# A change to a kernel

A Trainium2 kernel in Tile for eight cores. Each change is traced through the code before it is run; then its result is given, and at the end why.

## The inputs

From the reference program:

~~~python
D_MODEL = 1024
BATCH = 1
SEQ = 1024
DEPTH = 1
N_MEM = 256
RWKV_HEAD = 64
RWKV_WIDTH = D_MODEL
RWKV_HEADS = RWKV_WIDTH // RWKV_HEAD
DECAY_LORA = 64
AAA_LORA = 64
VRES_LORA = 32
RWKV_GN_EPS = 64e-5
CONV_WIDTH = D_MODEL
CONV_KERNEL = 31
LN_EPS = 1e-5
MEM_HEADS = 4
MEM_WIDTH = D_MODEL
MEM_HEAD_DIM = MEM_WIDTH // MEM_HEADS
N_BRANCH = 3
RMS_EPS = 1e-6
SHIFT_SIZES = (RWKV_WIDTH, RWKV_WIDTH, RWKV_WIDTH, DECAY_LORA, AAA_LORA)
REST_SIZES = (RWKV_WIDTH, 2 * CONV_WIDTH, CONV_WIDTH, MEM_WIDTH, MEM_WIDTH, N_BRANCH * D_MODEL)
RWKV_SHIFT = sum(SHIFT_SIZES)
N_IN = RWKV_SHIFT + sum(REST_SIZES)
kernel_name = "hybrid_rwkv7_conformer_memxattn_gated"
_first_inputs = setup_float32
_narrow_inputs = setup_float32
~~~

The reference program's inputs, by name, type and shape, before any split over the cores:

~~~text
x: bfloat16 [1, 1024, 1024]
mem: bfloat16 [1, 256, 1024]
g_norm: bfloat16 [1, 1024]
w_in: bfloat16 [1, 1024, 12416]
mu_shift: bfloat16 [1, 3200]
w0: bfloat16 [1, 1024]
w_decay_up: bfloat16 [1, 64, 1024]
a0: bfloat16 [1, 1024]
w_aaa_up: bfloat16 [1, 64, 1024]
k_k: bfloat16 [1, 1024]
k_a: bfloat16 [1, 1024]
r_k: bfloat16 [1, 16, 64]
gn_g: bfloat16 [1, 1024]
gn_b: bfloat16 [1, 1024]
w_proj_rwkv: bfloat16 [1, 1024, 1024]
w_vres_down: bfloat16 [0, 1024, 32]
mu_vres: bfloat16 [0, 32]
v0: bfloat16 [0, 1024]
w_vres_up: bfloat16 [0, 32, 1024]
b_glu: bfloat16 [1, 2048]
w_dw: bfloat16 [1, 31, 1024]
b_dw: bfloat16 [1, 1024]
ln_g: bfloat16 [1, 1024]
ln_b: bfloat16 [1, 1024]
w_proj_conv: bfloat16 [1, 1024, 1024]
b_proj_conv: bfloat16 [1, 1024]
g_mem_norm: bfloat16 [1, 1024]
w_mem_kv: bfloat16 [1, 1024, 2048]
w_proj_mem: bfloat16 [1, 1024, 1024]
w_out: bfloat16 [1, 1024, 1024]
g_final: bfloat16 [1024]
~~~

## The kernel

This version passes the check below. Parts that the changes do not touch are left out, as marked.

~~~python
import numpy as np
import ml_dtypes
import concourse.bass as bass
from concourse import mybir
BF = mybir.dt.bfloat16
F32 = mybir.dt.float32
I32 = mybir.dt.int32
ACTF = mybir.ActivationFunctionType
ALU = mybir.AluOpType
# ... lines 10 to 16 stand in the diff
    s["r_k"] = (None, C8, None)
    s["w_dw"] = (None, None, C8)
    s["w_decay_up"] = (None, None, C8)
    s["w_aaa_up"] = (None, None, C8)
    return s
def _constants():
    i = np.arange(128)
    p, t = i[:, None] % 64, np.arange(64)[None, :]
    cols = [np.eye(128)]
    cols += [-1.0 * (p < t), 1.0 * (p <= t)]
    cols += [1.0 * (p < t), 1.0 * (p <= t)]
    cols.append(1.0 * (p // 2 == t // 2))
    for b in (2, 4, 8, 16, 32):
        cols.append(1.0 * ((p // (2 * b) == t // (2 * b)) & (p // b != t // b)))
    cols += [1.0 * (p == t)] * 8
# ... lines 32 to 38 stand in the diff
    V, S, G, T, SP = nc.vector, nc.scalar, nc.gpsimd, nc.tensor, nc.sync
# ... lines 40 to 46 stand in the diff
        tc.tile_pool(name="wp", bufs=1) as PP,
        tc.tile_pool(name="tmp", bufs=2) as PT,
        tc.tile_pool(name="pmm", bufs=3, space=bass.MemoryType.PSUM) as PMM,
        tc.tile_pool(name="pwk", bufs=4, space=bass.MemoryType.PSUM) as PWK,
        tc.tile_pool(name="pst", bufs=1, space=bass.MemoryType.PSUM) as PST,
    ):
        def one(shape, dt, name):
            return P1.tile(shape, dt, name=name)
        PE_cm = tc.tile_pool(name="early", bufs=1)
        PE_ = PE_cm.__enter__()
        PA_cm = tc.tile_pool(name="earlya", bufs=1)
        PA = PA_cm.__enter__()
        def earlya(shape, dt, name):
            return PA.tile(shape, dt, name=name)
        def early(shape, dt, name):
            return PE_.tile(shape, dt, name=name)
        def f32t(name="f32"):
            return PT.tile([128, 520], F32, name=name, tag="f32", bufs=4)[:, 0:512]
        def bft(name="bft"):
            return PT.tile([128, 512], BF, name=name, tag="bft", bufs=4)
        def mm_ps(name="mm"):
            return PMM.tile([128, 512], F32, name=name, tag="mm")
        def wk_ps(name="wk"):
            return PWK.tile([128, 512], F32, name=name, tag="wk")
        def rsqrt(out, v, shape, tag, iters=2):
            t0 = PT.tile(shape, F32, name=f"nr{tag}")
            y = PT.tile(shape, F32, name=f"ny{tag}")
            V.tensor_scalar(t0[:].bitcast(I32), v.bitcast(I32), 1, None, op0=ALU.logical_shift_right)
            V.tensor_scalar(y[:].bitcast(I32), t0[:].bitcast(I32), -1.0, float(0x5F3759DF), op0=ALU.mult, op1=ALU.add)
            for it in range(iters):
                V.tensor_tensor(t0[:], y[:], y[:], op=ALU.mult)
                V.scalar_tensor_tensor(t0[:], t0[:], -0.5, v, op0=ALU.mult, op1=ALU.mult)
                V.scalar_tensor_tensor(out if it == iters - 1 else y[:], t0[:], 1.5, y[:], op0=ALU.add, op1=ALU.mult)
        cst = one([128, NCST], BF, "cst_sb")
        identt = one([128, 128], BF, "ident_sb")
        S.dma_start(out=identt[:], in_=cst_d[:, 0:128])
        ident = identt[:]
        mB = cst[:, 128:256]
        mK = cst[:, 256:384]
        m2 = cst[:, 384:448]
        moff = {b: cst[:, 448 + 64 * n:512 + 64 * n] for n, b in enumerate((2, 4, 8, 16, 32))}
        I8 = cst[:, 768:1280]
        blk64 = cst[:, 1280:1408]
        onesk = cst[:, 1408:1536]
# ... lines 91 to 103 stand in the diff
        def load_x(j):
            SP.dma_start(out=xall[:, j, :], in_=ins["x"][0, j * 128:(j + 1) * 128, :])
        w3 = ins["w_in"][0].rearrange("(k p) n -> p k n", p=128)
        def load_w(name, off, width=128, eng=SP, mult=128, idx=None):
            w = PW.tile([128, 8, width], BF, name=name, tag=f"w{width}", bufs=(6 if width == 128 else 2))
            eng.dma_start(out=w[:], in_=w3[:, :, bass.ds((pid if idx is None else idx) * mult + off, width)])
# ... lines 110 to 132 stand in the diff
        mTl = memx[:, 6144:8192].rearrange("p (a b) -> p a b", b=256)
        qT = memx[:, 4096:5120].rearrange("p (a b) -> p a b", b=512)
        qTl = memx[:, 5120:6144].rearrange("p (a b) -> p a b", b=512)
        pT = memx[:, 6144:7168].rearrange("p (a b) -> p a b", b=512)
# ... lines 137 to 168 stand in the diff
            row(38, ins["ln_b"][0].rearrange("(k p) -> k p", p=128))
            for i in range(8):
                n = 4 if i < 7 else 3
                G.dma_start(out=vrC[4 * i:4 * i + 4, 0:32 * n].rearrange("g (j c) -> g j c", c=32),
                            in_=ins["w_dw"][0, 4 * i:4 * i + n, :].rearrange("j (g c) -> g j c", c=32))
            ps = PMM.tile([128, 48], BF, name="vps", tag="mm")
            T.transpose(ps[:], vrB[:], ident[0:48, 0:48])
            V.tensor_copy(vecB[:], ps[:])
            ps = PMM.tile([128, 32], BF, name="vps", tag="mm")
# ... lines 178 to 213 stand in the diff
                V.scalar_tensor_tensor(dd[:, 1, :], ident, r1, dd[:, 0, :], op0=ALU.mult, op1=ALU.subtract)
                for q in range(2):
                    pt = PWK.tile([128, 4, 128], F32, name="xtp", tag="wk")
                    for k in range(4):
                        for z in range(2):
                            T.matmul(pt[:, k, :], xt[:, (q * 4 + k) * 128:(q * 4 + k + 1) * 128], dd[:, z, :], start=(z == 0), stop=(z == 1))
                    gb = vcol(gcol + 4 * q, 4).unsqueeze(2).to_broadcast([128, 4, 128])
                    mf = f32t("mf")
                    m3 = mf[:].rearrange("p (a b) -> p a b", a=4)
# ... lines 223 to 231 stand in the diff
                T.matmul(p[:], w[:, k, wsl], hT[:, k, half * 512:(half + 1) * 512], start=(k == 0), stop=(k == 7))
            return p
        full = slice(0, 128)
        sh = {}
        carry = {}
        def shifted(nm, w, half, mi):
            p = proj(w, full, half)
            if half == 0:
                sh[nm] = (early if nm == "v" else earlya)([128, 1024], BF, f"sh_{nm}")
                carry[nm] = one([128, 1], F32, f"cy_{nm}")
            o = sh[nm]
            q = f32t("shq")
            S.activation(q[:], p[:], ACTF.Copy, scale=vxc(mi))
            h0 = half * 512
            V.scalar_tensor_tensor(o[:, h0 + 1:h0 + 512], p[:, 0:511], vcol(mi), q[:, 1:512], op0=ALU.mult, op1=ALU.add)
# ... lines 247 to 249 left out
            else:
                V.scalar_tensor_tensor(o[:, h0:h0 + 1], carry[nm][:], vcol(mi), q[:, 0:1], op0=ALU.mult, op1=ALU.add)
        Pp = earlya([128, 16, 65], BF, "Pp")
        invP = earlya([128, 16, 64], BF, "invP")
        tha = {}
        emid = one([128, 16], F32, "emid")
        rho = one([128, 16], F32, "rho")
# ... lines 257 to 259 left out
        zer = early([128, 128], BF, "zer")
        V.memset(zer[:], 0.0)
        sps = PST.tile([128, 72], F32, name="sps", tag="st")
        def sep():
# ... lines 264 to 269 stand in the diff
            z = mm_ps()
            T.matmul(z[:], lora[0:64, :], tw[:], start=True, stop=True)
            th = f32t("thw")
            S.activation(th[:], z[:], ACTF.Tanh, bias=vxc(4), scale=0.5)
            z2 = mm_ps()
            T.matmul(z2[:], lora[64:128, :], sh["wa"][64:128, h0:h0 + 512], start=True, stop=True)
            tha[half] = f32t("tha")
            S.activation(tha[half][:], z2[:], ACTF.Tanh, bias=vxc(5), scale=0.5)
            V.tensor_scalar(th[:], th[:], -0.5 * EXPM05, -0.5 * EXPM05, op0=ALU.mult, op1=ALU.add)
            cum = f32t("cum")
            V.tensor_tensor_scan(cum[:], smask[:], th[:], 0.0, op0=ALU.mult, op1=ALU.add)
            cs = cum[:].rearrange("p (a b) -> p a b", b=64)
            mid = cs[:, :, 31:32]
            hh = slice(half * 8, half * 8 + 8)
            rel = PT.tile([128, 8, 65], F32, name="rel", tag="f32", bufs=4)
            V.tensor_tensor(rel[:, :, 1:65], cs, mid.to_broadcast([128, 8, 64]), op=ALU.subtract)
            V.tensor_scalar(rel[:, :, 0:1], mid, -1.0, None, op0=ALU.mult)
            S.activation(Pp[:, hh, :], rel[:], ACTF.Exp)
            S.activation(invP[:, hh, :], rel[:, :, 1:65], ACTF.Exp, scale=-1.0)
            S.activation(emid[:, hh].unsqueeze(2), mid, ACTF.Exp)
# ... lines 290 to 297 left out
        n2 = one([128, 16], F32, "n2")
        def b64(a):
            return a.rearrange("p (a b) -> p a b", b=64)
        def elementwise(half):
            hs = slice(half * 512, half * 512 + 512)
            ts = slice(half * 8, half * 8 + 8)
            r, k = sh["r"][:, hs], sh["k"][:, hs]
# ... lines 305 to 314 stand in the diff
            for h in range(2):
                sep()
                for j in range(8):
# ... lines 318 to 324 stand in the diff
            nn = PT.tile([128, 8], F32, name="nn", tag="nn")
            V.tensor_scalar(nn[:], sp[:], 1e-24, None, op0=ALU.max)
            V.reciprocal(n2[:, ts], nn[:])
            G.tensor_tensor(rk_p[:, hs], r, k2[:], op=ALU.mult)
        ABR = [early([128, 8, 2, 64], BF, f"ABR{a}") for a in range(2)]
        AKR = [early([128, 8, 2, 64], BF, f"AKR{a}") for a in range(2)]
        def a_mats(half, g):
# ... lines 332 to 344 left out
            V.tensor_tensor(AKR[half][:, g * 4:g * 4 + 4].rearrange("s j x t -> s j (x t)"), pk[:], mK.unsqueeze(1).to_broadcast([128, 4, 128]), op=ALU.mult)
        def time_major(half):
            ts = slice(half * 8, half * 8 + 8)
            pa = PWK.tile([128, 2, 8, 64], BF, name="tma", tag="wk")
            pb = PWK.tile([128, 2, 8, 64], BF, name="tmb", tag="wk")
            for h in range(2):
                sep()
                idq = ident[HS[h], 64 * h:64 * h + 64]
# ... lines 353 to 363 left out
            V.tensor_tensor(TMB[:, ts, :], pa[:, 1], n2[:, ts].unsqueeze(2).to_broadcast([128, 8, 64]), op=ALU.mult)
        WU = early([128, 16, 128], BF, "WU")
        GTd = early([128, 16, 128], BF, "GTd")
        G.memset(GTd[:], 0.0)
        PbL = {}
        for b in (2, 4, 8, 16, 32):
            PbL[b] = earlya([128, 512], BF, f"Pb{b}")
            G.tensor_copy(PbL[b][:], I8)
        Yf = {}
        def c8(a):
            return a.unsqueeze(1).to_broadcast([128, 8, 64])
        def inverse(half):
            ab = ABR[half][:, :, 0, :]
            L0 = PT.tile([128, 8, 64], BF, name="L0", tag="Lm", bufs=4)
# ... lines 378 to 381 left out
            def mk(b):
                Lb[b] = PT.tile([128, 8, 64], BF, name="Lb", tag="Lm", bufs=4)
                G.tensor_tensor(Lb[b][:], ab, c8(moff[b]), op=ALU.mult)
# ... lines 385 to 388 left out
            for h in range(2):
                sep()
                for j in range(8):
                    T.transpose(px[HS[h], j, :], Y[HS[h], j * 64:(j + 1) * 64], ident[HS[h], 64 * h:64 * h + 64])
            S.copy(X[:], px[:].rearrange("p a b -> p (a b)"))
            yield
            for b in (2, 4, 8, 16, 32):
# ... lines 396 to 421 left out
                yield
# ... lines 423 to 430 left out
        def solve(half):
            Y = Yf[half]
            pw = [PWK.tile([128, 4, 128], F32, name="pw", tag="wk") for _ in range(2)]
# ... lines 434 to 440 left out
        def chunk_mats(half):
            ts = slice(half * 8, half * 8 + 8)
# ... lines 443 to 445 left out
            T.matmul(pg[:].rearrange("p a b -> p (a b)"), ident, I8, start=True, stop=False, skip_group_check=True)
            for h in range(2):
                sep()
                for j in range(8):
                    J = half * 8 + j
                    T.matmul(pg[HS[h], j, :], WU[HS[h], J, 0:64], TMB[HS[h], J, :], start=False, stop=True, skip_group_check=True)
# ... lines 452 to 457 left out
            V.tensor_tensor(rho[:, half * 8:half * 8 + n].unsqueeze(2), Pp[:, half * 8:half * 8 + n, 64:65], emid[:, half * 8 + 1:half * 8 + n + 1].unsqueeze(2), op=ALU.mult)
            rD[half] = early([128, 8, 64], F32, f"rD{half}")
            V.tensor_tensor(rD[half][:, 0:n, :], pd[:, 0:n, :], rho[:, half * 8:half * 8 + n].unsqueeze(2).to_broadcast([128, n, 64]), op=ALU.mult)
            for h in range(2):
                S.copy(GTd[HS[h], ts, 64 * h:64 * h + 64], pg[HS[h]])
            V.tensor_tensor(AR[:, ts, 1, :], pq[:], AR[:, ts, 1, :], op=ALU.add)
        Sx = [one([128, 64], BF, f"Sx{j}") for j in range(16)]
        sdone = set()
        def state(J):
# ... lines 467 to 471 left out
            V.scalar_tensor_tensor(Sx[J + 1][:], sps[:, 0:64], rho[:, J:J + 1], d, op0=ALU.mult, op1=ALU.add)
        og = one([128, 8, 128], BF, "og")
        bon = rk_p
        rg = og[:].rearrange("p a b -> p (a b)")
        def output(half):
            po = PWK.tile([128, 8, 64], F32, name="po", tag="wk")
            T.matmul(po[:].rearrange("p a b -> p (a b)"), zer[:], I8, start=True, stop=False, skip_group_check=True)
            for h in range(2):
                sep()
                for j in range(8):
                    J = half * 8 + j
                    T.matmul(po[HS[h], j, :], ABR[half][HS[h], j, 1, :], WU[HS[h], J, 64:128], start=False, stop=False, skip_group_check=True)
                    T.matmul(po[HS[h], j, :], AKR[half][HS[h], j, 1, :], TMV[HS[h], J, :], start=False, stop=False, skip_group_check=True)
                    if J > 0:
                        T.matmul(po[HS[h], j, :], AR[HS[h], J, 1, :], Sx[J][HS[h], :], start=False, stop=(j == 7), skip_group_check=True)
            yield
            sq = f32t("gsq")
            S.activation(sq[:], po[:].rearrange("p a b -> p (a b)"), ACTF.Square)
            st = PT.tile([128, 2, 8], F32, name="gst", tag="gst")
            V.tensor_reduce(st[:, 0, :], po[:], axis=AX.X, op=ALU.add)
            V.tensor_reduce(st[:, 1, :], b64(sq[:]), axis=AX.X, op=ALU.add)
            V.tensor_scalar(st[:], st[:], 1.0 / 64, None, op0=ALU.mult)
            mv = PT.tile([128, 8], F32, name="gmv", tag="gmv")
            V.tensor_tensor(mv[:], st[:, 0, :], st[:, 0, :], op=ALU.mult)
            V.tensor_tensor(mv[:], st[:, 1, :], mv[:], op=ALU.subtract)
            V.tensor_scalar(mv[:], mv[:], 0.0, 64e-5, op0=ALU.max, op1=ALU.add)
            rr = PT.tile([128, 8], F32, name="grr", tag="grr")
            rsqrt(rr[:], mv[:], [128, 8], "g", iters=2)
# ... lines 500 to 507 stand in the diff
                for j in range(8):
                    T.transpose(pt[HS[h], j * 64:(j + 1) * 64], nb[HS[h], j * 64:(j + 1) * 64], ident[HS[h], 64 * h:64 * h + 64])
            ob = bft("gob")
            V.tensor_scalar(ob[:], pt[:], vxc(9), vxc(10), op0=ALU.mult, op1=ALU.add)
            hs = slice(half * 512, half * 512 + 512)
            V.tensor_tensor(ob[:], ob[:], bon[:, hs], op=ALU.add)
            V.tensor_tensor(og[:, half * 4:half * 4 + 4, :].rearrange("p a b -> p (a b)"), ob[:], rg[:, hs], op=ALU.mult)
        def bonus(half):
            hs = slice(half * 512, half * 512 + 512)
            p = mm_ps("bon")
            T.matmul(p[:], rkb[:], rk_p[:, hs], start=True, stop=True)
            V.tensor_tensor(bon[:, hs], p[:], sh["v"][:, hs], op=ALU.mult)
        def chain(half):
            shifted("wa", wwa, half, 3)
            decay(half)
            yield
            shifted("k", ww["k"], half, 1)
            yield
            shifted("r", ww["r"], half, 0)
            yield
            shifted("v", ww["v"], half, 2)
            yield
            elementwise(half)
            yield "ew"
            a_mats(half, 0)
            yield
            a_mats(half, 1)
            yield
            inv = inverse(half)
            next(inv)
            time_major(half)
            yield
            nx = 0
            for _ in inv:
# ... lines 542 to 544 left out
                yield
            solve(half)
            bonus(half)
            yield
            chunk_mats(half)
            yield "chunk"
            for J in range(half * 8, half * 8 + (8 if half == 0 else 7)):
                while J > 0 and J - 1 not in sdone:
                    yield
                state(J)
                sdone.add(J)
                yield
            while ("rg", half) not in flags:
                yield
            yield from output(half)
        sd_c = one([128, 8, 3, 128], BF, "sd_c")
        sd_m = one([128, 8, 3, 128], BF, "sd_m")
        rv_c = one([128, 8, 3, 128], BF, "rv_c")
        rv_m = one([128, 8, 3, 128], BF, "rv_m")
# ... lines 564 to 568 left out
        def load_wp(nm, pool, tag):
            wp[nm] = pool.tile([128, 8, 1024], BF, name=nm, tag=tag)
            SP.dma_start(out=wp[nm][:], in_=ins[nm][0].rearrange("(k p) n -> p k n", p=128))
# ... lines 572 to 575 left out
        def merge(w, half, dst):
            p = proj(w, full, half)
            th = f32t("thg")
            S.activation(th[:], p[:], ACTF.Tanh, scale=0.5)
            V.tensor_scalar(dst, ph4(th), 1.0, None, op0=ALU.add)
        def w1():
            return PW.tile([128, 8, 128], BF, name="act", tag="w128", bufs=6)
        def fill():
            wgb = load_w("wgb", 5248)
            wga = load_w("wga", 4224)
            wcg = load_w("wcg", 6272)
            wm1 = load_w("wmrg1", 9344 + 1024)
            cx = PP.tile([128, 8192], BF, name="cx", tag="wpA")
# ... lines 589 to 595 stand in the diff
                pg = proj(wgb, full, half)
                th = f32t("thg")
                S.activation(th[:], pg[:], ACTF.Tanh, bias=vxc(11), scale=0.5)
                V.tensor_scalar(th[:], th[:], 1.0, None, op0=ALU.add)
                yield
# ... lines 601 to 610 stand in the diff
                S.activation(th[:], p[:], ACTF.Tanh, scale=0.5)
                V.scalar_tensor_tensor(hv(sd_c, half, 1), ph4(th), 1.0, ph4(p), op0=ALU.add, op1=ALU.mult)
                yield
            for half in range(2):
                merge(wm1, half, hv(sd_c, half, 2))
                yield
            for half in range(2):
                pc = mm_ps("conv")
                for i in range(8):
                    for g in range(4):
                        T.matmul(pc[32 * g:32 * g + 32, :], dgs[:, i * 4 + g, :], up4[:, g, half * 512 + 4 * i:half * 512 + 4 * i + 512], start=(i == 0), stop=(i == 7), skip_group_check=True)
                S.activation(hv(sd_c, half, 0), ph4(pc), ACTF.Identity, bias=vcol(13))
                yield
            load_wp("w_proj_conv", PP, "wpA")
            a2a(rv_c[:].rearrange("p r b t -> p r (b t)"), sd_c[:].rearrange("p r b t -> p r (b t)"))
            hd = pid // 2
            par = pid % 2
            h4 = hT[:].rearrange("p k (j t) -> p (k j) t", t=128)
            G.tensor_copy(hq, h4[:, :, bass.ds(par * 64, 64)])
            hqm = hq.rearrange("p (k j) t -> p k (j t)", k=8)
            wkv = ins["w_mem_kv"][0].rearrange("(k p) n -> p k n", p=128)
            wmk = PW.tile([128, 8, 256], BF, name="wmk", tag="w256", bufs=2)
            SP.dma_start(out=wmk[:], in_=wkv[:, :, bass.ds(hd * 256, 256)])
            wmv = PW.tile([128, 8, 256], BF, name="wmv", tag="w256", bufs=2)
            SP.dma_start(out=wmv[:], in_=wkv[:, :, bass.ds(hd * 256 + 1024, 256)])
            kmT = one([128, 2, 256], BF, "kmT")
            vmm = one([128, 2, 256], BF, "vmm")
            pk = mm_ps("pk")
            for d in range(2):
                for k in range(8):
                    for z, mm_ in enumerate((mT, mTl)):
                        T.matmul(pk[:, d * 256:d * 256 + 256], wmk[:, k, d * 128:d * 128 + 128], mm_[:, k, :], start=(k == 0 and z == 0), stop=(k == 7 and z == 1))
            kmTl = one([128, 2, 256], BF, "kmTl")
# ... lines 644 to 649 stand in the diff
                for k in range(8):
                    T.matmul(pk[:, d * 256:d * 256 + 256], mT[:, k, d * 128:d * 128 + 128], wmv[:, k, :], start=(k == 0), stop=(k == 7))
            S.copy(vmm[:].rearrange("p a b -> p (a b)"), pk[:])
            yield
            wmg = load_w("wmg", 8320, width=256, mult=256, idx=hd)
            for d in range(2):
                p = mm_ps("pq")
# ... lines 657 to 660 left out
                yield
            def attn(j):
                p = mm_ps("psc")
                for d in range(2):
                    js = slice(j * 128, (j + 1) * 128)
# ... lines 666 to 668 left out
                mx = PT.tile([128, 1], F32, name="mx", tag="mx")
                V.tensor_reduce(mx[:], p[:, 0:256], axis=AX.X, op=ALU.max)
                V.tensor_scalar(mx[:], mx[:], -1.0 / 16, None, op0=ALU.mult)
                ex = PT.tile([128, 256], F32, name="ex", tag="ex")
                sm = PT.tile([128, 1], F32, name="sm", tag="sm")
                S.activation(ex[:], p[:, 0:256], ACTF.Exp, bias=mx[:], scale=1.0 / 16, accum_out=sm[:])
                V.reciprocal(sm[:], sm[:])
                pr = PT.tile([128, 256], BF, name="pr", tag="pr")
                V.tensor_scalar(pr[:], ex[:], sm[:], 0.5, op0=ALU.mult, op1=ALU.mult)
                return pr
            def attn2(j, pr):
                pt = PMM.tile([128, 2, 128], BF, name="ptp", tag="mm")
# ... lines 681 to 686 stand in the diff
            for d in range(2):
                p = mm_ps("pmg")
                for k in range(8):
                    T.matmul(p[:], wmg[:, k, d * 128:d * 128 + 128], hqm[:, k, :], start=(k == 0), stop=(k == 7))
                th = f32t("thg")
                S.activation(th[:], p[:], ACTF.Tanh, scale=0.5)
                sg = bft("sgm")
                V.scalar_tensor_tensor(sg[:], th[:], 1.0, p[:], op0=ALU.add, op1=ALU.mult)
                sgs.append(sg)
# ... lines 696 to 705 stand in the diff
                    prs = attn(3)
                yield
            for d in range(2):
                pa = mm_ps("patt")
                for m in range(2):
                    T.matmul(pa[:], vmm[:, m, d * 128:d * 128 + 128], pT[:, m, :], start=(m == 0), stop=(m == 1))
                V.tensor_tensor(sd_m[:, :, 0, d * 64:d * 64 + 64], pa[:].rearrange("p (j t) -> p j t", t=64), sgs[d][:].rearrange("p (j t) -> p j t", t=64), op=ALU.mult)
            load_wp("w_proj_mem", PP, "wpC")
# ... lines 714 to 737 stand in the diff
            for k in range(8):
                T.matmul(pvv[:, 0:128], onesk, dsq[:, k, :], start=(k == 0), stop=(k == 7))
            lv = PT.tile([128, 128], F32, name="lv", tag="ex")
            V.tensor_scalar(lv[:], pvv[:, 0:128], 1e-5, None, op0=ALU.add)
            lr = PT.tile([128, 128], F32, name="lr", tag="lr")
            rsqrt(lr[:], lv[:], [128, 128], "l", iters=2)
            lrb = PT.tile([128, 128], BF, name="lrb", tag="lrb")
# ... lines 745 to 788 stand in the diff
            for g in list(live):
                r = step(g)
                if r == "end":
                    live.remove(g)
                if g is c1 and r == "chunk":
                    PA_cm.__exit__(None, None, None)
# ... lines 795 to 809 stand in the diff
        xo = PW.tile([128, 1024], F32, name="xo", tag="w256", bufs=2)
        st = one([128, 4], F32, "fst")
        for n in range(2):
            p = mm_ps("pout")
            for o in range(8):
                T.matmul(p[:], yr[:, o, :], wp["w_out"][:, o, n * 512:(n + 1) * 512], start=(o == 0), stop=(o == 7))
            V.scalar_tensor_tensor(xo[:, n * 512:(n + 1) * 512], p[:], 0.5, xr[:, n * 512:(n + 1) * 512], op0=ALU.mult, op1=ALU.add)
            sq = bft("fsq")
            S.activation(sq[:], xo[:, n * 512:(n + 1) * 512], ACTF.Square, accum_out=st[:, n:n + 1])
        V.tensor_tensor(st[:, 2:3], st[:, 0:1], st[:, 1:2], op=ALU.add)
        V.tensor_scalar(st[:, 2:3], st[:, 2:3], 1.0 / 1024, 1e-6, op0=ALU.mult, op1=ALU.add)
        rsqrt(st[:, 3:4], st[:, 2:3], [128, 1], "f", iters=2)
        fo = PW.tile([128, 1024], BF, name="fo", tag="w128", bufs=6)
        V.scalar_tensor_tensor(fo[:], xo[:], st[:, 3:4], gfin[:], op0=ALU.mult, op1=ALU.mult)
        every = PP.tile([128, 8, 1024], BF, name="every", tag="wpA")
# ... lines 825 to 829 left out
        for q in range(2):
            (SP if q == 0 else S).dma_start(out=out3[:, q * 4:q * 4 + 4, :], in_=every[:, q * 4:q * 4 + 4, :])
        PL_cm.__exit__(None, None, None)
        PE_cm.__exit__(None, None, None)
~~~

## The check

Each version is built for the chip and then run in the instruction-level simulator with its race detector on. The run must end, and the outputs must be finite and agree with the reference within bounds. A version can fail by a data race, a semaphore race, a deadlock, NaN or inf, wrong values, a read of memory that it has not written, or a refusal by the build. The simulator fills memory that was never written with NaN and refuses most reads of bytes that still belong to an earlier tile. Tile gives a tile its slot at its first write; tiles of one tag take their slots in the order in which the code first writes them, while other ready work may be reordered; a deadlock over slots is found when the kernel is built. The race detector takes semaphore waits and drains, with what follows from them, as order. Queue order serves between TensorE's matmuls and transposes, except in the row-tile case below; on another engine it does not order a compute instruction's write after an earlier compute instruction's read, whatever the distance. It also counts as data races, when nothing orders them, two engines on one PSUM bank and 32-partition quadrant, reads included; two matmuls from different row tiles of one tiling mode into one bank and quadrant; and two Pool instructions in which different Q7 cores both read or both write the same 16 partitions, the cores being counted from each operand's start partition. A wait on an engine's compute instruction covers its earlier compute instructions. Most reads of SBUF or PSUM bytes last written under another tensor's name are refused, padding included.

## Change 1, to the kernel above

~~~diff
--- before.py
+++ after.py
@@ -10,7 +10,8 @@
 AX = mybir.AxisListType
 GROUP = [list(range(8))]
 C8 = ("core_a", "core_b", "hbm")
-INA = (0, 1, 2, 3, 4, 5, 6, 7, 8) + tuple(range(14, 22))
+INA = (0, 1, 2, 3) + tuple(range(14, 22))
+IND = (4, 5, 6, 7, 8, 11, 12)
 EXPM05 = float(np.exp(-0.5))
 def input_shard_spec():
     s = {k: (None, C8) for k in ("w0", "a0", "k_k", "k_a", "gn_g", "gn_b", "b_dw")}
@@ -32,7 +33,9 @@
     cols.append(1.0 * (i[:, None] // 64 == i[None, :] // 64))
     cols.append(np.full((128, 128), 1.0 / 1024))
     cols.append(np.ones((128, 128)))
+    late = 1.0 * (i[:, None] == np.arange(1024)[None, :] // 128)
     cols.append(1.0 * (i[:, None] % 32 == np.arange(32)[None, :]))
+    cols.append(late)
     return np.concatenate([np.asarray(c, np.float32) for c in cols], axis=1).astype(ml_dtypes.bfloat16)
 def kernel(tc, ins, outs):
     nc = tc.nc
@@ -40,7 +43,7 @@
     pid = nc.partition_id()
     cst_np = _constants()
     cst_d = nc.inline_tensor(cst_np, name="cst")
-    NCST = cst_np.shape[1]
+    NCST = cst_np.shape[1] - 1024
     with (
         tc.tile_pool(name="one", bufs=1) as P1,
         tc.tile_pool(name="win", bufs=6) as PW,
@@ -91,13 +94,15 @@
         ones1 = cst[:, 1536:1664]
         sel32 = cst[:, 1664:1696]
         vrA = one([32, 128], BF, "vrA")
+        vrD = one([32, 128], BF, "vrD")
         vrB = one([48, 128], BF, "vrB")
         vrC = one([32, 128], BF, "vrC")
         V.memset(vrA[:], 0.0)
+        V.memset(vrD[:], 0.0)
         V.memset(vrB[:], 0.0)
         V.memset(vrC[:], 0.0)
         def row(r, ap, eng=G):
-            vr = vrA if r in INA else vrB
+            vr = vrA if r in INA else (vrD if r in IND else vrB)
             eng.dma_start(out=vr[r:r + ap.shape[0], :], in_=ap)
         xall = PP.tile([128, 8, 1024], BF, name="xall", tag="wpA")
         x_t = [xall[:, j, :] for j in range(8)]
@@ -110,23 +115,29 @@
             return w
         row(14, ins["g_norm"][0].rearrange("(k p) -> k p", p=128), S)
         row(0, ins["mu_shift"][0, :3072].rearrange("(s c) -> s c", s=3)[:, bass.ds(pid * 128, 128)], S)
-        row(3, ins["mu_shift"][:, 3072:3200], S)
-        row(4, ins["w0"][:, :], S)
-        row(5, ins["a0"][:, :], S)
-        row(6, ins["k_k"][:, :], SP)
-        row(7, ins["k_a"][:, :], SP)
         row(8, ins["r_k"][0].rearrange("(o h) n -> o (h n)", o=1))
         for j in range(4):
             load_x(j)
-        SP.dma_start(out=cst[:], in_=cst_d[:, :])
+        row(3, ins["mu_shift"][:, 3072:3200], SP)
         wwa = PW.tile([128, 8, 128], BF, name="wwa", tag="w128")
         SP.dma_start(out=wwa[:], in_=w3[:, :, 3072:3200])
+        row(4, ins["w0"][:, :], SP)
+        row(5, ins["a0"][:, :], SP)
+        lora = one([128, 128], BF, "lora")
+        SP.dma_start(out=lora[0:64, :], in_=ins["w_decay_up"][0])
+        SP.dma_start(out=lora[64:128, :], in_=ins["w_aaa_up"][0])
         ww = {}
         ww["k"] = load_w("wk", 1024)
-        for j in range(4, 8):
+        row(6, ins["k_k"][:, :], SP)
+        row(7, ins["k_a"][:, :], SP)
+        row(11, ins["b_glu"][0].rearrange("(s c) -> s c", s=2)[:, bass.ds(pid * 128, 128)], SP)
+        for j in range(4, 6):
             load_x(j)
         ww["r"] = load_w("wr", 0)
+        for j in range(6, 8):
+            load_x(j)
         ww["v"] = load_w("wv", 2048)
+        SP.dma_start(out=cst[:], in_=cst_d[:, 0:NCST])
         memx = PP.tile([128, 8192], BF, name="memx", tag="wpC")
         hq = memx[:, 0:4096].rearrange("p (a b) -> p a b", b=64)
         mT = memx[:, 4096:6144].rearrange("p (a b) -> p a b", b=256)
@@ -137,32 +148,35 @@
         mem_t = [memx[:, i * 1024:(i + 1) * 1024] for i in range(2)]
         for i in range(2):
             SP.dma_start(out=mem_t[i], in_=ins["mem"][0, i * 128:(i + 1) * 128, :])
-        lora = one([128, 128], BF, "lora")
-        SP.dma_start(out=lora[0:64, :], in_=ins["w_decay_up"][0])
-        SP.dma_start(out=lora[64:128, :], in_=ins["w_aaa_up"][0])
         vecA = one([128, 32], F32, "vecA")
         vecB = one([128, 48], F32, "vecB")
         vecC = one([128, 32], F32, "vecC")
+        vecD = one([128, 32], F32, "vecD")
+        vxD = one([128, 16], F32, "vxD")
         vxA = one([128, 16], F32, "vxA")
         vxB = one([128, 16], F32, "vxB")
         def vcol(i, n=1):
-            return (vecA if i in INA else vecB)[:, i:i + n]
+            return (vecA if i in INA else (vecD if i in IND else vecB))[:, i:i + n]
         def vxc(i):
-            return (vxA if i < 9 else vxB)[:, i:i + 1]
+            return (vxA if i < 4 else (vxD if i in IND else vxB))[:, i:i + 1]
         def vec_a():
             ps = PMM.tile([128, 32], BF, name="vps", tag="mm")
             T.transpose(ps[:], vrA[:], ident[0:32, 0:32])
             V.tensor_copy(vecA[:], ps[:])
             V.tensor_scalar(vxA[:, 0:4], vecA[:, 0:4], -1.0, 1.0, op0=ALU.mult, op1=ALU.add)
-            V.tensor_scalar(vxA[:, 4:6], vecA[:, 4:6], 0.5, None, op0=ALU.mult)
-            V.tensor_scalar(vxA[:, 6:7], vecA[:, 6:7], -1.0, None, op0=ALU.mult)
-            V.tensor_scalar(vxA[:, 7:8], vecA[:, 7:8], 0.5, None, op0=ALU.mult)
-            V.tensor_scalar(vxA[:, 8:9], vecA[:, 7:8], -0.5, 1.0, op0=ALU.mult, op1=ALU.add)
+        def vec_d():
+            ps = PMM.tile([128, 32], BF, name="vps", tag="mm")
+            T.transpose(ps[:], vrD[:], ident[0:32, 0:32])
+            V.tensor_copy(vecD[:], ps[:])
+            V.tensor_scalar(vxD[:, 11:12], vecD[:, 12:13], 0.5, None, op0=ALU.mult)
+            V.tensor_scalar(vxD[:, 4:6], vecD[:, 4:6], 0.5, None, op0=ALU.mult)
+            V.tensor_scalar(vxD[:, 6:7], vecD[:, 6:7], -1.0, None, op0=ALU.mult)
+            V.tensor_scalar(vxD[:, 7:8], vecD[:, 7:8], 0.5, None, op0=ALU.mult)
+            V.tensor_scalar(vxD[:, 8:9], vecD[:, 7:8], -0.5, 1.0, op0=ALU.mult, op1=ALU.add)
         rkb = one([128, 128], BF, "rkb")
         def vec_b():
             row(9, ins["gn_g"][:, :])
             row(10, ins["gn_b"][:, :])
-            row(11, ins["b_glu"][0].rearrange("(s c) -> s c", s=2)[:, bass.ds(pid * 128, 128)])
             row(13, ins["b_dw"][:, :])
             row(22, ins["g_mem_norm"][0].rearrange("(k p) -> k p", p=128))
             row(30, ins["ln_g"][0].rearrange("(k p) -> k p", p=128))
@@ -178,36 +192,38 @@
             T.transpose(ps[:], vrC[:], ident[0:32, 0:32])
             V.tensor_scalar(vecC[:], ps[:], 0.5, None, op0=ALU.mult)
             V.tensor_scalar(vxB[:, 9:11], vecB[:, 9:11], 0.5, None, op0=ALU.mult)
-            V.tensor_scalar(vxB[:, 11:12], vecB[:, 12:13], 0.5, None, op0=ALU.mult)
             V.tensor_scalar(rkb[:], blk64, vcol(8), 0.5, op0=ALU.mult, op1=ALU.mult)
         hT = PP.tile([128, 8, 1024], BF, name="hT", tag="wpB")
         ss = one([128, 10], F32, "ss")
         rs = one([128, 10], F32, "rs")
         vs = one([128, 10], F32, "vs")
-        def norm_group(tiles, c0, gcol, tag):
+        def norm_gen(tiles, c0, gcol, tag, late=False):
             n = len(tiles)
             for i, xt in enumerate(tiles):
-                sq = PT.tile([128, 1024], BF, name="sqx", tag=f"sq{i % 2}", bufs=1)
-                if i % 2 == 0:
+                sq = PT.tile([128, 1024], BF, name="sqx", tag=f"sq{i // 2 if late else i % 2}", bufs=1)
+                if (i % 2 == 0 and not late) or (late and i >= 2):
                     S.activation(sq[:], xt, ACTF.Square, accum_out=ss[:, c0 + i:c0 + i + 1])
                 else:
                     V.scalar_tensor_tensor(sq[:], xt, 1.0, xt, op0=ALU.mult, op1=ALU.mult, accum_out=ss[:, c0 + i:c0 + i + 1])
             V.tensor_scalar(vs[:, c0:c0 + n], ss[:, c0:c0 + n], 1.0 / 1024, 1e-6, op0=ALU.mult, op1=ALU.add)
             rsqrt(rs[:, c0:c0 + n], vs[:, c0:c0 + n], [128, n], tag, iters=2)
+            if gcol == 14:
+                for i, xt in enumerate(tiles):
+                    V.tensor_scalar(xt, xt, rs[:, c0 + i:c0 + i + 1], None, op0=ALU.mult)
+            yield
             for i, xt in enumerate(tiles):
                 r1 = rs[:, c0 + i:c0 + i + 1]
                 if gcol == 14:
-                    xs = PT.tile([128, 1024], BF, name="xs", tag="xb", bufs=2)
-                    V.tensor_scalar(xs[:], xt, r1, None, op0=ALU.mult)
                     pt = PWK.tile([128, 8, 128], BF, name="xtp", tag="wk")
                     for k in range(8):
-                        T.transpose(pt[:, k, :], xs[:, k * 128:(k + 1) * 128], ident)
+                        T.transpose(pt[:, k, :], xt[:, k * 128:(k + 1) * 128], ident)
                     o = hT[:, :, (c0 + i) * 128:(c0 + i) * 128 + 128]
                     if i % 2 == 0:
                         V.tensor_tensor(o, pt[:], vcol(gcol, 8).unsqueeze(2).to_broadcast([128, 8, 128]), op=ALU.mult)
                     else:
                         for k in range(8):
                             S.activation(o[:, k, :], pt[:, k, :], ACTF.Copy, scale=vcol(gcol + k))
+                    yield
                     continue
                 dd = PT.tile([128, 2, 128], BF, name="dd", tag="dd", bufs=2)
                 V.tensor_scalar(dd[:, 0, :], ident, r1, None, op0=ALU.mult)
@@ -223,9 +239,19 @@
                     V.tensor_tensor(m3, pt[:], gb, op=ALU.mult)
                     S.copy(mT[:, q * 4:q * 4 + 4, i * 128:i * 128 + 128], m3)
                     G.tensor_tensor(mTl[:, q * 4:q * 4 + 4, i * 128:i * 128 + 128], m3, mT[:, q * 4:q * 4 + 4, i * 128:i * 128 + 128], op=ALU.subtract)
+        wup = one([128, 512], BF, "wup")
+        V.memset(wup[:], 0.0)
+        def warm(n):
+            p = mm_ps("warm")
+            for _ in range(n):
+                T.matmul(p[:], wup[:, 0:128], wup[:], start=True, stop=True)
+        def norm_group(*a, **k):
+            for _ in norm_gen(*a, **k):
+                pass
+        warm(17)
         vec_a()
         norm_group(x_t[0:4], 0, 14, "a")
-        vec_b()
+        vec_d()
         def proj(w, wsl, half, out=None):
             p = out if out is not None else mm_ps()
             for k in range(8):
@@ -264,6 +290,8 @@
             T.matmul(sps[:, 64:72], zer[:], zer[:, 0:8], start=True, stop=True)
         HS = [slice(0, 64), slice(64, 128)]
         def decay(half):
+            if half == 0:
+                pass
             h0 = half * 512
             tw = PT.tile([64, 512], BF, name="tw", tag="tw", bufs=1)
             S.activation(tw[:], sh["wa"][0:64, h0:h0 + 512], ACTF.Tanh)
@@ -305,10 +333,10 @@
             kkn = bft("kkn")
             V.tensor_scalar(kkn[:], k, vxc(6), None, op0=ALU.mult)
             sq = bft("kksq")
-            V.tensor_tensor(sq[:], kkn[:], kkn[:], op=ALU.mult)
+            S.activation(sq[:], k, ACTF.Square, scale=vxc(6))
             V.tensor_tensor(AR[:, ts, 0, :], b64(kkn[:]), Pp[:, ts, 0:64], op=ALU.mult)
             aneg = bft("aneg")
-            V.tensor_scalar(aneg[:], tha[half][:], -0.5, -0.5, op0=ALU.mult, op1=ALU.add)
+            S.activation(aneg[:], tha[half][:], ACTF.Copy, bias=-0.5, scale=-0.5)
             V.tensor_tensor(aneg[:], aneg[:], kkn[:], op=ALU.mult)
             V.tensor_tensor(BT[:, ts, :], b64(aneg[:]), invP[:, ts, :], op=ALU.mult)
             sp = PWK.tile([128, 8], F32, name="ssq", tag="wk")
@@ -318,7 +346,7 @@
                     T.matmul(sp[HS[h], j:j + 1], sq[HS[h], j * 64:(j + 1) * 64], ones1[HS[h], 0:1], start=True, stop=True)
             V.tensor_tensor(AR[:, ts, 1, :], b64(r), Pp[:, ts, 1:65], op=ALU.mult)
             kf = bft("kf")
-            V.tensor_scalar(kf[:], tha[half][:], vxc(7), vxc(8), op0=ALU.mult, op1=ALU.add)
+            S.activation(kf[:], tha[half][:], ACTF.Identity, bias=vxc(8), scale=vxc(7))
             k2 = bft("k2")
             V.tensor_tensor(k2[:], k, kf[:], op=ALU.mult)
             V.tensor_tensor(KT[:, ts, :], b64(k2[:]), invP[:, ts, :], op=ALU.mult)
@@ -500,8 +528,8 @@
             nd_ = f32t("gnd")
             V.tensor_tensor(b64(nd_[:]), po[:], st[:, 0, :].unsqueeze(2).to_broadcast([128, 8, 64]), op=ALU.subtract)
             nb = bft("gnb")
-            yield
             V.tensor_tensor(b64(nb[:]), b64(nd_[:]), rr[:].unsqueeze(2).to_broadcast([128, 8, 64]), op=ALU.mult)
+            yield "stats"
             pt = PWK.tile([128, 512], BF, name="gtp", tag="wk")
             for h in range(2):
                 sep()
@@ -589,7 +617,6 @@
             up = cx[:, 0:1056]
             up4 = cx[:, 1056:1056 + 4208].rearrange("p (g t) -> p g t", g=4)
             dgs = cx[:, 5632:5632 + 1024].rearrange("p (a b) -> p a b", a=32)
-            G.tensor_tensor(dgs, vecC[:].unsqueeze(2).to_broadcast([128, 32, 32]), sel32.unsqueeze(1).to_broadcast([128, 32, 32]), op=ALU.mult)
             G.memset(up[:, 0:30], 0.0)
             G.memset(up[:, 1054:1056], 0.0)
             for half in range(2):
@@ -601,10 +628,11 @@
                 pa = proj(wga, full, half)
                 V.scalar_tensor_tensor(up[:, 30 + half * 512:30 + half * 512 + 512], pa[:], vcol(11), th[:], op0=ALU.add, op1=ALU.mult)
                 yield
+            G.tensor_tensor(dgs, vecC[:].unsqueeze(2).to_broadcast([128, 32, 32]), sel32.unsqueeze(1).to_broadcast([128, 32, 32]), op=ALU.mult)
             for j in range(4):
                 for g in range(4):
                     (SP if g < 3 else G).dma_start(out=up4[32 * j:32 * j + 32, g, :], in_=up[32 * g:32 * g + 32, j:j + 1052])
-            norm_group(mem_t, 8, 22, "m")
+            yield from norm_gen(mem_t, 8, 22, "m")
             for half in range(2):
                 p = proj(wcg, full, half)
                 th = f32t("thg")
@@ -644,6 +672,7 @@
             S.copy(kmT[:].rearrange("p a b -> p (a b)"), pk[:])
             V.tensor_tensor(kmTl[:].rearrange("p a b -> p (a b)"), pk[:], kmT[:].rearrange("p a b -> p (a b)"), op=ALU.subtract)
             yield
+            wrg = load_w("wrg", 3200)
             wq = load_w("wq", 7296, width=256, mult=256, idx=hd)
             pk = mm_ps("pk")
             for d in range(2):
@@ -681,6 +710,14 @@
                 for d in range(2):
                     T.transpose(pt[:, d, :], pr[:, d * 128:(d + 1) * 128], ident)
                 V.tensor_copy(pT[:, :, j * 128:(j + 1) * 128], pt[:])
+            for half in range(2):
+                hs = slice(half * 512, half * 512 + 512)
+                p = proj(wrg, full, half)
+                th = f32t("thg")
+                S.activation(th[:], p[:], ACTF.Tanh, scale=0.5)
+                V.scalar_tensor_tensor(rg[:, hs], th[:], 1.0, p[:], op0=ALU.add, op1=ALU.mult)
+                flags.add(("rg", half))
+                yield
             prs = attn(0)
             yield
             sgs = []
@@ -696,10 +733,11 @@
                 attn2(d, prs)
                 prs = attn(d + 1)
                 yield
+            lng = ln()
             wm0 = load_w("wmrg0", 9344)
             wm2 = load_w("wmrg2", 9344 + 2048)
-            wrg = load_w("wrg", 3200)
             for half in range(2):
+                next(lng, None)
                 merge(wm2, half, hv(sd_m, half, 1))
                 attn2(2 + half, prs)
                 if half == 0:
@@ -714,24 +752,19 @@
             yield
             for half in range(2):
                 merge(wm0, half, hv(sd_m, half, 2))
-                yield
+                next(lng, None)
+                yield
+            load_wp("w_proj_rwkv", PP, "wpB")
             a2a(rv_m[:].rearrange("p r b t -> p r (b t)"), sd_m[:].rearrange("p r b t -> p r (b t)"))
-            for half in range(2):
-                hs = slice(half * 512, half * 512 + 512)
-                p = proj(wrg, full, half)
-                th = f32t("thg")
-                S.activation(th[:], p[:], ACTF.Tanh, scale=0.5)
-                V.scalar_tensor_tensor(rg[:, hs], th[:], 1.0, p[:], op0=ALU.add, op1=ALU.mult)
-                if half == 1:
-                    load_wp("w_proj_rwkv", PP, "wpB")
-                flags.add(("rg", half))
-                yield
+            for _ in lng:
+                yield
+        def ln():
             pm = mm_ps("lnm")
             for k in range(8):
                 T.matmul(pm[:, 0:128], onesk, rv_c[:, k, 0, :], start=(k == 0), stop=(k == 7))
-            dlt = w1()
+            dlt = PT.tile([128, 8, 128], BF, name="dlt", tag="xb", bufs=1)
             V.tensor_tensor(dlt[:], rv_c[:, :, 0, :], pm[:, 0:128].unsqueeze(1).to_broadcast([128, 8, 128]), op=ALU.subtract)
-            dsq = w1()
+            dsq = PT.tile([128, 8, 128], BF, name="dsq", tag="sq1", bufs=1)
             S.activation(dsq[:], dlt[:], ACTF.Square)
             yield
             pvv = mm_ps("lnv")
@@ -745,44 +778,53 @@
             V.tensor_copy(lrb[:], lr[:])
             V.tensor_tensor(dlt[:], dlt[:], lrb[:].unsqueeze(1).to_broadcast([128, 8, 128]), op=ALU.mult)
             yield
-            act_c = w1()
+            act_c = one([128, 8, 128], BF, "act_c")
             for k in range(8):
                 G.tensor_scalar(dlt[:, k, :], dlt[:, k, :], vcol(30 + k), vcol(38 + k), op0=ALU.mult, op1=ALU.add)
-            th = w1()
+            th = PT.tile([128, 8, 128], BF, name="lnth", tag="sq0", bufs=1)
             S.activation(th[:], dlt[:], ACTF.Tanh, scale=0.5)
             V.scalar_tensor_tensor(act_c[:], th[:], 1.0, dlt[:], op0=ALU.add, op1=ALU.mult)
             V.scalar_tensor_tensor(act_c[:], act_c[:], 0.25, rv_c[:, :, 1, :], op0=ALU.mult, op1=ALU.mult)
             yield
-            yield from branch(act_c, wp["w_proj_conv"], rv_c[:, :, 2, :], yacc, bias=True)
-            act_m = PW.tile([128, 4, 2, 2, 64], BF, name="act_m", tag="w128", bufs=6)
-            for th_ in range(2):
-                V.tensor_copy(act_m[:, :, :, th_, :], rv_m[:].rearrange("p (h q) b t -> p h q b t", q=2)[:, :, th_, 0, :].rearrange("p h (b t) -> p h b t", b=2))
-            ytmp = w1()
-            yield from branch(act_m[:].rearrange("p h b q t -> p (h b) (q t)"), wp["w_proj_mem"], rv_m[:, :, 1, :], ytmp)
-            V.tensor_tensor(yacc[:], yacc[:], ytmp[:], op=ALU.add)
+            acts.append(act_c)
+        acts = []
         flags = set()
         yacc = one([128, 8, 128], BF, "yacc")
         def branch(act, w, gate, dst, bias=False):
             for q in range(2):
                 p = mm_ps("ybr")
+                if bias:
+                    T.matmul(p[:], bp8[:], sel8[:, q * 512:q * 512 + 512], start=True, stop=False, skip_group_check=True)
                 for o in range(4):
                     oo = q * 4 + o
-                    pr_ = p[:, o * 128:(o + 1) * 128]
                     for k in range(8):
-                        T.matmul(pr_, w[:, k, oo * 128:(oo + 1) * 128], act[:, k, :], start=(k == 0), stop=(k == 7 and not bias))
-                    if bias:
-                        T.matmul(pr_, bpj[:, oo * 128:(oo + 1) * 128], ones1[0:1, :], start=False, stop=True)
+                        T.matmul(p[:, o * 128:(o + 1) * 128], w[:, k, oo * 128:(oo + 1) * 128], act[:, k, :], start=(k == 0 and not bias), stop=(k == 7), skip_group_check=bias)
                 V.tensor_tensor(dst[:, q * 4:q * 4 + 4, :], ph4(p), gate[:, q * 4:q * 4 + 4, :], op=ALU.mult)
                 yield
-        bpj = one([1, 1024], BF, "bpj")
-        SP.dma_start(out=bpj[:], in_=ins["b_proj_conv"][:, :])
+        bp8 = one([8, 128], BF, "bp8")
+        SP.dma_start(out=bp8[:], in_=ins["b_proj_conv"][0].rearrange("(k p) -> k p", p=128))
+        sel8 = one([8, 1024], BF, "sel8")
+        SP.dma_start(out=sel8[:], in_=cst_d[0:8, NCST:NCST + 1024])
         wp = {}
         c0, c1, fl = chain(0), chain(1), fill()
+        n2g = norm_gen(x_t[4:8], 4, 14, "c", late=True)
         def step(g):
             return next(g, "end")
-        while next(c0) != "ew":
+        step(n2g)
+        step(c0)
+        step(c0)
+        step(c0)
+        step(n2g)
+        step(c0)
+        step(fl)
+        step(n2g)
+        step(fl)
+        step(n2g)
+        step(c0)
+        step(n2g)
+        vec_b()
+        while step(n2g) != "end":
             pass
-        norm_group(x_t[4:8], 4, 14, "c")
         step(c1)
         live = [c0, fl, c1]
         while c1 in live:
@@ -795,15 +837,24 @@
                     PL_cm = tc.tile_pool(name="latea", bufs=1, reuse_waits="tile")
                     PL = PL_cm.__enter__()
                     load_wp("w_out", PL, "w_out")
+                if g is c1 and r == "stats":
+                    while fl in live:
+                        if step(fl) == "end":
+                            live.remove(fl)
+                    for _ in branch(acts[0], wp["w_proj_conv"], rv_c[:, :, 2, :], yacc, bias=True):
+                        pass
         rv_r = w1()
         gfin = PW.tile([128, 1024], BF, name="gfin", tag="w128", bufs=6)
         SP.dma_start(out=gfin[:], in_=ins["g_final"][:].partition_broadcast(128))
         xr = PW.tile([128, 1024], BF, name="xr", tag="w128", bufs=6)
         SP.dma_start(out=xr[:], in_=ins["x"][0][bass.ds(pid * 128, 128), :])
         a2a(rv_r[:], og[:])
-        while fl in live:
-            if step(fl) == "end":
-                live.remove(fl)
+        act_m = PW.tile([128, 4, 2, 2, 64], BF, name="act_m", tag="w128", bufs=6)
+        for th_ in range(2):
+            V.tensor_copy(act_m[:, :, :, th_, :], rv_m[:].rearrange("p (h q) b t -> p h q b t", q=2)[:, :, th_, 0, :].rearrange("p h (b t) -> p h b t", b=2))
+        ytmp = w1()
+        for q, _ in enumerate(branch(act_m[:].rearrange("p h b q t -> p (h b) (q t)"), wp["w_proj_mem"], rv_m[:, :, 1, :], ytmp)):
+            V.tensor_tensor(yacc[:, q * 4:q * 4 + 4, :], yacc[:, q * 4:q * 4 + 4, :], ytmp[:, q * 4:q * 4 + 4, :], op=ALU.add)
         yr = w1()
         for q, _ in enumerate(branch(rv_r, wp["w_proj_rwkv"], rv_m[:, :, 2, :], yr)):
             V.tensor_tensor(yr[:, q * 4:q * 4 + 4, :], yr[:, q * 4:q * 4 + 4, :], yacc[:, q * 4:q * 4 + 4, :], op=ALU.add)
~~~

### Trace

1. The hunks in order.
- INA shrinks; IND = (4..8, 11, 12) is new. `late`, 1024 columns, is appended after `sel32`; NCST subtracts 1024.
- vrD is added, and `row` has three targets. Row, x, lora and cst loads are reordered, with `cst` loaded from columns 0:NCST.
- vecD, vxD and `vec_d` are added, with changed `vcol`/`vxc` routing.
- `norm_group` becomes the generator `norm_gen`, with in-place scaling of xt.
- `wup`/`warm(17)` are added, and `vec_d()` takes the place of `vec_b()`.
- `elementwise` moves three ops to ScalarE.
- `output` yields "stats" after nb.
- In `fill`, dgs moves down, wrg/rg moves up, and the layer norm becomes `ln()` on tags xb, sq1, sq0.
- `branch` takes its bias from bp8/sel8. The start-up steps are hand ordered, c1's "stats" drains fl, and the tail does the memory branch.

2. Constants. Does `late` shift an old slice? It is last, after `sel32`, which `cst[:, 1664:1696]` reads, so NCST = 1696 and `cst_d[:, 0:NCST]` fills `cst` exactly. sel8 reads `cst_d[0:8, 1696:2720]`; row k holds 1 where column // 128 == k. Shapes [8,1024] agree on both sides.

3. Column routing, index by index.
- vcol(0..2), vcol(3) and vcol(14..21) go to vecA, and rows 0..3 and 14..21 of vrA are loaded.
- Rows 4, 5, 6, 7, 8 and 11..12 land in vrD (memset first, 32 rows).
- vxc(0..3) reads vxA[:,0:4], written in `vec_a`. vxc(4..8) and vxc(11) read vxD, and `vec_d` writes 4:6, 6:7, 7:8, 8:9 and 11:12. vxc(9), vxc(10) read vxB[:,9:11], kept in `vec_b`.
- vcol(8) in `vec_b` reads vecD, written earlier by `vec_d`.

No index is read unwritten. `vec_d` comes before any chain step, so decay's `vxc(4)` is written first.

4. Start-up steps by hand.
- n2g 1: squares, rsqrt, scaling.
- c0 1..3: wa with decay, k, r.
- n2g 2: tile 4. c0 4: v. fl 1: wgb, tanh for half 0.
- n2g 3: tile 5. fl 2: wga, `up` for half 0. n2g 4: tile 6.
- c0 5: elementwise, "ew". n2g 5: tile 7. Then vec_b, n2g's end, c1 1.

c0 and fl read only hT columns 0:512 here, which the first norm_group wrote. fl 3 and c1 read 512:1024 after all four late tiles. c0 has taken exactly five yields, as the old loop did.

5. Could the slot of tag wpA deadlock? cx and xall share wpA. fl 1 now first writes cx with `G.memset(up[:, 0:30], 0.0)`, while tiles 5..7 of xall are still read by code below it. The memset must await xall's release, hence n2g 3..5. What do those need?
- Transposes of already scaled xt, ident, and wk slots (four).
- vecA, and VectorE or ScalarE for evacuation into hT.

Nothing there uses cx. Behind the memset, `up`'s write for half 0 holds one mm slot (`pa`) and one f32 slot (`thg`). The wk order xtp4, xtp5, xtp6, ssq, xtp7 contains only tiles independent of cx: ssq needs kkn's square, and its reader is `nn`. elementwise takes no f32 or mm tile, while its tha was already written. `vec_b` takes two mm slots beside `pa`, and three exist.

If Pool stands at the memset, `vec_b`'s G DMAs and `rk_p` stand behind it, yet n2g needs neither. The graph runs n2g → xall released → memset → `up`, with no arc back.

6. Tag w128, six slots: wwa, wk, wr, wv, wgb, wga, then, on slots that earlier ones free, wcg, wm1, wrg, wm0, wm2. In the tail come rv_r, gfin, xr, act_m, ytmp, yr: six. fo, the seventh, takes a slot such as rv_r's, freed after the rwkv branch and before fo's inputs are done. Six suffice.

7. In-place scaling: `V.tensor_scalar(xt, xt, rs...)` overwrites xall. Does anyone need raw x? The residual `xr` is loaded afresh from `ins["x"]`. The squares on ScalarE precede the write through `ss`, `vs` and `rs`. The memory tiles (gcol 22) skip it and still use r1 in `dd`.

8. dgs reads vecC. fl reaches the moved line in its fifth step, in the main loop, after `vec_b()`. Its columns 5632..6655 lie clear of up4 (1056..5263). `norm_gen(mem_t, 8, 22, "m")` reads vecB, also written by then.

9. The ScalarE ops.
- Square(scale·k) with scale −k_k equals kkn².
- Identity with bias vxc(8) and scale vxc(7) gives the old mult-add.
- `ACTF.Copy, bias=-0.5, scale=-0.5` uses immediates.

The skill page on ScalarE gives out = func(scale·in + bias), with scale and bias as immediates or [128,1] operands; the tables page mentions operand handling for Copy without forbidding a bias. The result is −0.5·th − 0.5, as before. A builder rule here is not visible; this remains a small risk.

10. The rg move. rg aliases og, written in `fill` before og's output. `output` multiplies rg[:, hs] into og's same columns elementwise, behind the flag. wrg's proj reads hT, and `load_wp("w_proj_rwkv", PP, "wpB")` follows every hT read: wm0's merges stand just above it.

11. `ln` runs four next calls: half 0 and half 1 of wm2, then of wm0. Its three yields are spent, so the fourth call runs branchless to `acts.append`; `next(lng, None)` swallows the end. rv_c's exchange was issued earlier. dlt (xb), dsq (sq1) and lnth (sq0) are 2048 bytes each; sq0 and sq1 held only earlier sqx tiles. lnth is written after dsq is consumed, in a different slot. act_c has its own buffer.

12. "stats". c1 is last in `list(live)`, so emptying fl there cannot leave a stale step. Nor can c1 reach it without ("rg", 1). c0 passes its flag no later than c1 and ends in the same pass at the latest. Held across the drain is nb, one of four bft slots; sgm takes two. po's last read is nd_, ahead of the yield, so the wk slot frees. `acts[0]` exists once fl ends.

13. Bias in `branch`. `start=True` over all 512 columns of the bank, K = 8, then eight matmuls per slice with start False. The PSUM page says a first matmul clears the bank's bits and sets those of its columns, so the rest add. out[p, o·128+t] = b[oo·128+p], the intended value. With bias False each slice starts at k == 0 after the previous slice has closed, so the cleared bits spoil nothing. K = 8 and K = 128 matmuls are not two row tiles of one mode. bp8 and sel8 both start at partition 0.

14. The tail. act_m and both branches follow fl's exchange of rv_m. yacc is written whole at "stats", then ytmp is added per q after its yield, and yr per q. `warm` writes an mm tile nobody reads, from a memset wup, with start each time.

15. Space. P1 grows by about 256+128+64+1024+2048+256+2048−2048 = 3776 bytes, and xb drops from 4096 to 2048: net about 1.7 KiB. The total cannot be formed.

16. Weighing: no fault followed to a failure. The riskiest new access is the early write of cx over xall; it closes because n2g's transposes `T.transpose(pt[:, k, :], xt[...], ident)` depend on nothing cx feeds. What remains is space and the Copy bias at build, then slots. The forecast is a pass.

Verdict before the run: it passes the check (chance of passing: 78 in 100).

### Result

The version passed the check.

## Why change 1 passed

A near version read memory that it had not written, or went out of bounds:

~~~text
concourse.bass_interp.WorkerFailure: Worker process crashed during simulation: 1 (exit code 1), 2 (exit code 1), 3 (exit code 1), 4 (exit code 1), 5 (exit code 1), 6 (exit code 1), 7 (exit code 1), 8 (exit code 1)
Worker 1 raised RuntimeError: Attempt to read data for sbuf tensor vxB_177 (id: 25) accessed memory that's uninitialized
(The other workers' errors are in this exception's `raised`, and on stderr.)
~~~

From that version to this one:

~~~diff
--- before.py
+++ after.py
@@ -12,5 +12,5 @@
 C8 = ("core_a", "core_b", "hbm")
 INA = (0, 1, 2, 3) + tuple(range(14, 22))
-IND = (4, 5, 6, 7, 8)
+IND = (4, 5, 6, 7, 8, 11, 12)
 EXPM05 = float(np.exp(-0.5))
 def input_shard_spec():
@@ -131,4 +131,5 @@
         row(6, ins["k_k"][:, :], SP)
         row(7, ins["k_a"][:, :], SP)
+        row(11, ins["b_glu"][0].rearrange("(s c) -> s c", s=2)[:, bass.ds(pid * 128, 128)], SP)
         for j in range(4, 6):
             load_x(j)
@@ -158,5 +159,5 @@
             return (vecA if i in INA else (vecD if i in IND else vecB))[:, i:i + n]
         def vxc(i):
-            return (vxA if i < 4 else (vxD if i < 9 else vxB))[:, i:i + 1]
+            return (vxA if i < 4 else (vxD if i in IND else vxB))[:, i:i + 1]
         def vec_a():
             ps = PMM.tile([128, 32], BF, name="vps", tag="mm")
@@ -168,4 +169,5 @@
             T.transpose(ps[:], vrD[:], ident[0:32, 0:32])
             V.tensor_copy(vecD[:], ps[:])
+            V.tensor_scalar(vxD[:, 11:12], vecD[:, 12:13], 0.5, None, op0=ALU.mult)
             V.tensor_scalar(vxD[:, 4:6], vecD[:, 4:6], 0.5, None, op0=ALU.mult)
             V.tensor_scalar(vxD[:, 6:7], vecD[:, 6:7], -1.0, None, op0=ALU.mult)
@@ -176,5 +178,4 @@
             row(9, ins["gn_g"][:, :])
             row(10, ins["gn_b"][:, :])
-            row(11, ins["b_glu"][0].rearrange("(s c) -> s c", s=2)[:, bass.ds(pid * 128, 128)])
             row(13, ins["b_dw"][:, :])
             row(22, ins["g_mem_norm"][0].rearrange("(k p) -> k p", p=128))
@@ -192,5 +193,4 @@
             V.tensor_scalar(vecC[:], ps[:], 0.5, None, op0=ALU.mult)
             V.tensor_scalar(vxB[:, 9:11], vecB[:, 9:11], 0.5, None, op0=ALU.mult)
-            V.tensor_scalar(vxB[:, 11:12], vecB[:, 12:13], 0.5, None, op0=ALU.mult)
             V.tensor_scalar(rkb[:], blk64, vcol(8), 0.5, op0=ALU.mult, op1=ALU.mult)
         hT = PP.tile([128, 8, 1024], BF, name="hT", tag="wpB")
@@ -618,5 +618,4 @@
             up4 = cx[:, 1056:1056 + 4208].rearrange("p (g t) -> p g t", g=4)
             dgs = cx[:, 5632:5632 + 1024].rearrange("p (a b) -> p a b", a=32)
-            G.tensor_tensor(dgs, vecC[:].unsqueeze(2).to_broadcast([128, 32, 32]), sel32.unsqueeze(1).to_broadcast([128, 32, 32]), op=ALU.mult)
             G.memset(up[:, 0:30], 0.0)
             G.memset(up[:, 1054:1056], 0.0)
@@ -630,4 +629,5 @@
                 V.scalar_tensor_tensor(up[:, 30 + half * 512:30 + half * 512 + 512], pa[:], vcol(11), th[:], op0=ALU.add, op1=ALU.mult)
                 yield
+            G.tensor_tensor(dgs, vecC[:].unsqueeze(2).to_broadcast([128, 32, 32]), sel32.unsqueeze(1).to_broadcast([128, 32, 32]), op=ALU.mult)
             for j in range(4):
                 for g in range(4):
~~~

The risky place is the start order: `step(fl)` runs twice before `vec_b()`. The first step issues `S.activation(th[:], pg[:], ACTF.Tanh, bias=vxc(11), scale=0.5)`, the second reads `vcol(11)`. Both hold because 11 and 12 are in `IND`: `row(11, ...)` loads them into vrD on SP before `vec_d()`, which transposes vrD into vecD and writes `vxD[:, 11:12]`. `vec_d()` stands above every `step`.

In the near version `IND` ended at 8, `vxc` sent 11 to vxB, and `vxB[:, 11:12]` was written only inside `vec_b()`. The message names tensor vxB as uninitialized. It does not name the reader, but the printed code leaves one. vxB is read only through `vxc`, there with 9, 10 or 11; vxc(9) and vxc(10) are read in `output`, after `vec_b()` has written them, so the unwritten read is that Tanh bias of half 0. The deciding rule is the check's: a read of memory that the version has not written fails. Tile can order a read only after writes that the code has already issued, so a read issued ahead of its only writer meets unwritten memory.

The moved dgs line closes the same gap for vecC. vecC is written in `vec_b()`, yet the near version read it in fill's first step. Now the line follows both halves, in fill's fifth step, after `vec_b()`. That vecC read alone is not run, nor is the near version's early `vcol(11)` from vecB.

The trace in hindsight. Step 3 decided it: it sends 11 to vxD and finds `vec_d` writing `11:12`. Step 4 supplies the order, with two fill steps before `vec_b`, and step 8 closes the vecC read behind the moved dgs line. Step 3 argues the order only for decay's `vxc(4)` and for `vcol(8)` in `vec_b`, and the closing step ranks the early cx write over xall highest, whereas the near version broke at index 11. Recounted: the 3776 bytes of step 15, the fifth fill step, and the three yields of `ln`. Step 11's exchange rests on `a2a`, whose body is left out. The pass settles the doubts over space, slots and the Copy bias at build and in the simulator; it settles nothing about a chip.

To carry over. When generator steps are hand ordered ahead of a setup function, list every constant column each step reads and check that its writer is issued earlier, under the tensor that the index routing now selects.
